# A change to a kernel

A Trainium2 kernel in raw Bass. Each change is traced through the code before it is run; then its result is given, and at the end why.

## The inputs

From the reference program:

~~~python
D_MODEL = 1024
BATCH = 1
SEQ = 256
DEPTH = 1
GRID_W = 64
CTX_LEN = 256
HEAD_DIM = 64
D_MIX = D_MODEL
NA_HEADS = (D_MIX // 2) // HEAD_DIM
NA_WIDTH = NA_HEADS * HEAD_DIM
NA_WIN_R = 8
NA_WIN_C = 16
DIFF_QK = HEAD_DIM
DIFF_V = 2 * DIFF_QK
DIFF_HEADS = (D_MIX - NA_WIDTH) // DIFF_V
DIFF_WIDTH = DIFF_HEADS * DIFF_V
DIFF_QK_WIDTH = 2 * DIFF_HEADS * DIFF_QK
QKV_WIDTH = 3 * NA_WIDTH + 2 * DIFF_QK_WIDTH + DIFF_WIDTH
Q_BLOCK = 128
ROPE_THETA = 10000.0
PEER_HEADS = 8
PEER_NKEYS = 128
PEER_EXPERTS = PEER_NKEYS * PEER_NKEYS
PEER_QDIM = 256
PEER_TOPK = 16
TOKEN_BLOCK = 128
N_MOD = 6
EPS = 1e-6
kernel_name = "hybrid_natten_diffattn_peer_block"
_drawn_inputs = setup_inputs
def setup_inputs(seed: int = 0) -> dict:
    key = jax.random.key(seed)
    ks = jax.random.split(key, 16)
    nrm = lambda k, shape, s: s * jax.random.normal(k, shape, jnp.float32)
    return {
        "x": nrm(ks[0], (BATCH, SEQ, D_MODEL), 1.0),
        "c": nrm(ks[1], (BATCH, D_MODEL), 1.0),
        "ctx": nrm(ks[2], (BATCH, CTX_LEN, D_MODEL), 1.0),
        "c_ctx": nrm(ks[3], (D_MODEL,), 1.0),
        "w_ada": nrm(ks[4], (DEPTH, D_MODEL, N_MOD * D_MODEL), 0.5 * D_MODEL ** -0.5),
        "b_ada": nrm(ks[5], (DEPTH, N_MOD * D_MODEL), 0.02),
        "g_norm": 1.0 + nrm(ks[6], (DEPTH, 4, D_MODEL), 0.02),
        "w_in": nrm(ks[7], (DEPTH, D_MODEL, QKV_WIDTH), D_MODEL ** -0.5),
        "na_rel_bias": nrm(ks[8], (DEPTH, NA_HEADS, 2 * NA_WIN_R - 1, 2 * NA_WIN_C - 1), 0.1),
        "diff_lambda": nrm(ks[9], (DEPTH, 4, DIFF_QK), 0.1),
        "diff_subln": 1.0 + nrm(ks[10], (DEPTH, DIFF_V), 0.02),
        "w_out": nrm(ks[11], (DEPTH, D_MIX, D_MODEL), D_MIX ** -0.5),
        "peer_wq": nrm(ks[12], (DEPTH, D_MODEL, PEER_HEADS * PEER_QDIM), D_MODEL ** -0.5),
        "peer_keys": nrm(ks[13], (DEPTH, PEER_HEADS, 2, PEER_NKEYS, PEER_QDIM // 2), (PEER_QDIM // 2) ** -0.5),
        "peer_u": nrm(ks[14], (DEPTH, PEER_EXPERTS, D_MODEL), D_MODEL ** -0.5),
        "peer_v": nrm(ks[15], (DEPTH, PEER_EXPERTS, D_MODEL), D_MODEL ** -0.5),
    }
def setup_inputs(seed=0):
    import zlib
    import numpy as np
    out = dict(_drawn_inputs(seed))
    spreads = {}
    factors = {'na_rel_bias': 3.813, 'diff_lambda': 2.72}
    for name, (base, spread) in spreads.items():
        noise = np.random.default_rng([zlib.crc32(name.encode()), seed]).standard_normal(out[name].shape)
        drawn = base * np.exp(spread * noise) if base else spread * noise
        out[name] = __import__('jax').numpy.asarray(drawn.astype(out[name].dtype))
    for name, factor in factors.items():
        out[name] = (out[name] * factor).astype(out[name].dtype)
    return out
~~~

## The kernel

This version passes the check below. Parts that the changes do not touch are left out, as marked.

~~~python
import concourse.bass as bass
from concourse import mybir
from contextlib import ExitStack, contextmanager
D = 1024
T = 256
CTX = 256
LC = T + CTX
P = 128
NC = D // P
HD = 64
GRID_W = 64
WIN_C = 16
WIN_R = 8
NA_HEADS = 8
DIFF_HEADS = 4
LAMBDA_INIT = 0.2
EPS = 1e-6
SCALE = HD ** -0.5
PH = 8
NK = 128
TOPK = 16
NMOD = 6
MASKED = -1e30
REMOVED = -3.0e38
PW = 1024
HALF = NK // 2
GATES0 = 84
KP0, QP0, VP0, WO0, WQ0, U0, V0 = 0, 8, 16, 24, 32, 48, 176
PIECES = 304
ADA_N = 256
ADA_BLOCKS = NMOD * D // ADA_N
ADA_FIRST = 2 * D // ADA_N
SH1, SC1, GT1, SH2, SC2, GT2 = (k * NC for k in range(NMOD))
C_ID, C_ONE, C_IOTA, C_PERM, C_SEL, C_I16, C_END = 0, 128, 256, 384, 512, 514, 530
S_B, S_G, S_LN, S_END = 0, 48, 80, 81
R_COS, R_SIN, R_MASK, R_LAM, R_END = 0, 256, 512, 768, 1024
class Steps:
    def __init__(self, eng, sem):
        self.eng, self.sem, self.n, self.local = eng, sem, 0, 0
    def add(self, ins):
        ins.then_inc(self.sem, 1)
        self.n = self.n + 1
        self.local += 1
    def wait(self):
        self.eng.wait_ge(self.sem, self.n)
    def link(self, ins):
        self.add(ins)
        self.wait()
    def drained(self):
        self.eng.drain()
@contextmanager
def repeat(eng, times, steps, per_time):
    base, local = steps.n, steps.local
    with eng.Fori(0, times) as i:
        steps.n = base + i * per_time
        yield i
    assert steps.local - local == per_time, (steps.local - local, per_time)
    steps.n = base + times * per_time
def program(nc, xT_d, cT_d, cst_d, small_d, tab_d, ada_d, bias_d, keys_d, stream_d, out_d):
    f32, f32r, u32 = mybir.dt.float32, mybir.dt.float32r, mybir.dt.uint32
    ALU = mybir.AluOpType
    ACT = mybir.ActivationFunctionType
    AX = mybir.AxisListType.X
    ds = bass.ds
    whole = ExitStack()
    with whole:
        def on(stack, name, shape, dt=f32):
            return stack.enter_context(nc.sbuf_tensor(name, shape, dt))
        def sem(name):
            return whole.enter_context(nc.semaphore(name))
        raw = on(whole, "raw", [P, 4, PW])
        hi = on(whole, "hi", [P, 2, PW], f32r)
        lo = on(whole, "lo", [P, 2, PW], f32r)
        x1T = on(whole, "x1T", [P, NC, T])
        cst = on(whole, "cst", [P, C_END])
        small = on(whole, "small", [P, S_END])
        mod = on(whole, "mod", [P, NMOD * NC, 2])
        gs = on(whole, "gs", [P, 2, NC, 2])
        gg = on(whole, "gg", [P, 2, NC])
        fin = on(whole, "fin", [P, 16])
        mhalf = on(whole, "mhalf", [P, 8])
        lng = on(whole, "lng", [P, 1])
        var = on(whole, "var", [P, 16])
        rms = on(whole, "rms", [P, 16])
        w_hi = on(whole, "w_hi", [P, 2, T], f32r)
        w_lo = on(whole, "w_lo", [P, 2, T], f32r)
        place1 = ExitStack()
        tok_hi = on(place1, "tok_hi", [P, NC, T], f32r)
        tok_lo = on(place1, "tok_lo", [P, NC, T], f32r)
        place1.close()
        x1n = on(whole, "x1n", [P, 2, D])
        ggB = on(whole, "ggB", [P, D])
        on(whole, "below_place2", [P, D])
        place2 = ExitStack()
        xT = on(place2, "xT", [P, NC, LC])
        kT = on(place2, "kT", [P, NC, LC])
        qraw = on(place2, "qraw", [P, 4, T])
        dvar = on(place2, "dvar", [P, 8])
        drms = on(place2, "drms", [P, 8])
        qz = on(place2, "qz", [P, 16, T])
        vN = on(place2, "vN", [P, 4, D])
        ada = on(place2, "ada", [P, 4, NC, ADA_N])
        cT = on(place2, "cT", [P, NC, 2])
        cS = on(place2, "cS", [P, NC, 32])
        rows = on(place2, "rows", [P, 2, ADA_N])
        turned = on(place2, "turned", [P, 2, T])
        diag = turned[:, :, :].rearrange("p a (b t) -> p (a b) t", t=P)
        rstd = on(place2, "rstd", [P, LC])
        tab = on(place2, "tab", [P, R_END])
        lamt = on(place2, "lamt", [P, 2, HD])
        lam = on(place2, "lam", [P, 4])
        mraw = on(place2, "mraw", [P, 4])
# ... lines 113 to 136 left out
        TAIL = 96
        late = ExitStack()
        on(late, "below_tail", [P, TAIL * T])
        sc = on(late, "sc", [P, 32, NK])
        sv = on(late, "sv", [P, 32, TOPK])
        si = on(late, "si", [P, 32, TOPK])
        work = on(late, "work", [P, 4, NK])
        m16 = on(late, "m16", [P, 4, TOPK])
        i16 = on(late, "i16", [P, 4, TOPK], u32)
        cand = on(late, "cand", [P, TOPK * TOPK])
        ab = on(late, "ab", [P, 2, TOPK], u32)
        abf = on(late, "abf", [P, 2, TOPK])
        eq = on(late, "eq", [P, 2, TOPK, TOPK])
        best = on(late, "best", [P, 2, PH, TOPK])
        ijs = on(late, "ijs", [P, 2, 2, PH, TOPK])
        gate = on(late, "gate", [P, 2 * PH, TOPK])
        gsum = on(late, "gsum", [P, 2 * PH])
        late.close()
        act_t = on(whole, "act_t", [P, NK, T])
        slot = on(whole, "slot", [P, 3, T])
        ohi = on(whole, "ohi", [P, 16, HALF])
        idx = on(whole, "idx", [P, 16])
        ghj = on(whole, "ghj", [P, 16, NK])
        fout = act_t[:, 0:16, :].rearrange("p (a c) t -> p a (c t)", a=4)
        PB = [whole.enter_context(nc.psum_tensor(f"PB{b}", [P, 512], f32)) for b in range(8)]
        x_loaded, c_loaded, cst_loaded, small_loaded, tab_loaded = map(
            sem, ["x_loaded", "c_loaded", "cst_loaded", "small_loaded", "tab_loaded"])
        bias_loaded, keys_loaded = sem("bias_loaded"), sem("keys_loaded")
        ada_first = [sem(f"ada_first{k}") for k in range(4)]
        ada_loaded = [sem(f"ada_loaded{k}") for k in range(4)]
        raw_loaded = [sem(f"raw_loaded{k}") for k in range(4)]
        hi_ready, lo_ready = sem("hi_ready"), sem("lo_ready")
        hi_used, piece_done = sem("hi_used"), sem("piece_done")
        dve_step, act_step, pool_step = sem("dve_step"), sem("act_step"), sem("pool_step")
        zeroed, silu_done = sem("zeroed"), sem("silu_done")
        xsq_done, xcol_done, xvar_ready, xrms_ready, xdiag_ready, xbc_done, xbc_copied = map(
            sem, ["xsq_done", "xcol_done", "xvar_ready", "xrms_ready", "xdiag_ready", "xbc_done", "xbc_copied"])
        xsum_ready, ysum_ready, x1sum_ready = map(sem, ["xsum_ready", "ysum_ready", "x1sum_ready"])
        ada_used, rows_ready, mod_summed, mod_ready = map(
            sem, ["ada_used", "rows_ready", "mod_summed", "mod_ready"])
        h_ready, h_hi_ready, h_lo_ready = sem("h_ready"), sem("h_hi_ready"), sem("h_lo_ready")
        kq_copied, v_copied = sem("kq_copied"), sem("v_copied")
        swapped, roped = sem("swapped"), sem("roped")
        lam_dot, lam_exp = sem("lam_dot"), sem("lam_exp")
        bias_ready = sem("bias_ready")
        scored, max_ready, exp_done, prob_ready = map(sem, ["scored", "max_ready", "exp_done", "prob_ready"])
        transposed, probT_ready, pv_done, att_copied = map(
            sem, ["transposed", "probT_ready", "pv_done", "att_copied"])
        dsq_done, dcol_done, dvar_ready, drms_ready, ddiag_ready, dbc_done, att_ready = map(
            sem, ["dsq_done", "dcol_done", "dvar_ready", "drms_ready", "ddiag_ready", "dbc_done", "att_ready"])
        tok_hi_ready, tok_lo_ready = sem("tok_hi_ready"), sem("tok_lo_ready")
        ysq_done, yg_ready, ycol_done, yvar_ready, yrms_ready, ydiag_ready, ybc_done, x1_ready = map(
            sem, ["ysq_done", "yg_ready", "ycol_done", "yvar_ready", "yrms_ready", "ydiag_ready", "ybc_done",
                  "x1_ready"])
        x1sq_done, x1col_done, x1var_ready, x1rms_ready, x1diag_ready, x1bc_done, h2_ready = map(
            sem, ["x1sq_done", "x1col_done", "x1var_ready", "x1rms_ready", "x1diag_ready", "x1bc_done",
                  "h2_ready"])
        q_copied, s_done, s_copied = sem("q_copied"), sem("s_done"), sem("s_copied")
        act_done = sem("act_done")
        best_ready, gexp_done, gate_ready, slotT_done, slot_ready = map(
            sem, ["best_ready", "gexp_done", "gate_ready", "slotT_done", "slot_ready"])
        ohi_ready, ghj_ready, gate_done, weighted = map(sem, ["ohi_ready", "ghj_ready", "gate_done", "weighted"])
        final_rows, final_rows_copied = sem("final_rows"), sem("final_rows_copied")
        w_hi_ready, w_lo_ready = sem("w_hi_ready"), sem("w_lo_ready")
        ftile_done, fsq_done, fvar_ready, frms_ready, y_ready, out_ready, out_stored = map(
            sem, ["ftile_done", "fsq_done", "fvar_ready", "frms_ready", "y_ready", "out_ready", "out_stored"])
        ident = cst[:, C_ID:C_ID + P]
        ones = cst[:, C_ONE:C_ONE + P]
        iota = cst[:, C_IOTA:C_IOTA + P]
        perm = cst[:, C_PERM:C_PERM + P]
        sel = cst[:, C_SEL:C_SEL + 2]
        iota16 = cst[:, C_I16:C_I16 + TOPK]
        units = [("d", h, t) for h in range(DIFF_HEADS) for t in range(2)]
        units += [("n", h, t) for h in range(NA_HEADS) for t in range(2)]
        maps_of, k = [], 0
        for kind, _, _ in units:
            n = 2 if kind == "d" else 1
            maps_of.append(list(range(k, k + n)))
            k += n
        N_UNITS = len(units)
        N_AHEADS = DIFF_HEADS + NA_HEADS
        def ada_bank(b):
            return 5 if b < ADA_FIRST and b % 2 else 6
        ATT_ORDER = [4, 5, 6, 7, 0, 1, 2, 3]
        unit_of_map = [u for u, ks in enumerate(maps_of) for _ in ks]
        QUADS = T // 4
        TWELVE_AT = [0, 1, 3, 4, 6, 7, 9, 10, 12]
        EIGHT_AT = [0, 2, 3, 5, 6, 7, 8]
        block = whole.enter_context(nc.Block())
        @block.sync
        def _(sp):
            def load(n, k):
                sp.dma_start(raw[:, k, :], stream_d[ds(n, 1), :, :].rearrange("a p w -> p (a w)")
                             ).then_inc(raw_loaded[k], 16)
            sp.wait_ge(ada_loaded[1], 16)
            for k in range(4):
                load(k, k)
            with sp.Fori(1, PIECES // 4) as i:
                for k in range(4):
                    sp.wait_ge(lo_ready, 4 * i + k - 3)
                    load(4 * i + k, k)
            for k in range(4):
                sp.wait_ge(out_ready, k + 1)
                sp.dma_start(out_d[0, (k // 2) * P:(k // 2 + 1) * P, (k % 2) * 512:(k % 2 + 1) * 512],
                             fout[:, k, 0:512]).then_inc(out_stored, 16)
            sp.wait_ge(out_stored, 64)
        @block.gpsimd
        def _(pool):
            own = Steps(pool, pool_step)
            def load_ada(b, k):
                pool.dma_start(ada[:, k, :, :],
                               ada_d[ds(b, 1), :, :].rearrange("a p (c n) -> p (a c) n", c=NC)
                               ).then_inc(ada_loaded[k], 16)
            def inverse_root(out, of, ready, count, done):
                pool.wait_ge(ready, count)
                nc.gpsimd.tensor_tensor(out, of, mhalf[:, 0:out.shape[1]], ALU.pow).then_inc(done, 1)
            own.link(nc.gpsimd.memset(mhalf[:, :], -0.5))
            for k in range(4):
                pool.wait_ge(ada_used, k + 1)
                load_ada(4 + k, k)
                if k == 1:
                    inverse_root(rms[:, 0:4], var[:, 0:4], xvar_ready, 4, xrms_ready)
            with pool.Fori(2, ADA_BLOCKS // 4) as i:
                for k in range(4):
                    pool.wait_ge(ada_used, 4 * i + k - 3)
                    load_ada(4 * i + k, k)
            pool.wait_ge(ada_used, ADA_BLOCKS)
            pool.dma_start(bias, bias_d).then_inc(bias_loaded, 16)
            pool.wait_ge(bias_loaded, 16)
            pool.wait_ge(tab_loaded, 16)
            nc.gpsimd.tensor_tensor(bias, bias, tab[:, None, R_MASK:R_MASK + T].to_broadcast([P, 16, T]),
                                    ALU.add).then_inc(bias_ready, 1)
            for d in range(DIFF_HEADS):
                inverse_root(drms[:, 2 * d:2 * d + 2], dvar[:, 2 * d:2 * d + 2], dvar_ready, 2 * d + 2, drms_ready)
            inverse_root(rms[:, 4:6], var[:, 4:6], yvar_ready, 2, yrms_ready)
            inverse_root(rms[:, 6:8], var[:, 6:8], x1var_ready, 2, x1rms_ready)
            pool.wait_ge(x1_ready, 4)
            pool.wait_ge(pv_done, N_AHEADS)
            pool.dma_start(keys[:, :, :], keys_d).then_inc(keys_loaded, 16)
            pool.wait_ge(slot_ready, 3)
            def one_hot(q, part, b):
                own.add(nc.gpsimd.tensor_copy(idx[:, 4 * b:4 * b + 4], slot[:, 0, ds(4 * q, 4)]))
                own.drained()
                for e in range(4 * b, 4 * b + 4):
                    nc.gpsimd.tensor_scalar(ohi[:, e, :], iota[:, HALF * part:HALF * (part + 1)], idx[:, e:e + 1],
                                            None, ALU.is_equal).then_inc(ohi_ready, 1)
            for part in range(2):
                for b in range(4):
                    if part:
                        pool.wait_ge(gate_done, QUADS - 3 + b)
                    one_hot(b, part, b)
                with repeat(pool, QUADS // 4 - 1, own, 4) as i:
                    for b in range(4):
                        pool.wait_ge(gate_done, QUADS * part + 4 * i + b + 1)
                        one_hot(4 * i + b + 4, part, b)
            inverse_root(rms[:, 8:10], fin[:, 4:6], fvar_ready, 1, frms_ready)
            pool.wait_ge(final_rows_copied, 6)
            for g in range(4):
                pool.wait_ge(y_ready, g + 1)
                nc.gpsimd.tensor_tensor(fout[:, g, 0:512], fout[:, g, 0:512],
                                        x1n[:, g // 2, (g % 2) * 512:(g % 2 + 1) * 512],
                                        ALU.add).then_inc(out_ready, 1)
        @block.scalar
        def _(act):
            def hi_of(m, turn, k):
                act.wait_ge(raw_loaded[k], 16 * turn + 16)
                if not (isinstance(m, int) and m < 2):
                    act.wait_ge(hi_used, m - 1)
                    act.wait_ge(lo_ready, m - 1)
                nc.scalar.copy(hi[:, k % 2, :], raw[:, k, :]).then_inc(hi_ready, 1)
            def lead(n):
                m = n + 2
                if m < PIECES:
                    hi_of(m, m // 4, m % 4)
# ... lines 311 to 329 left out
            for c in range(NC):
                act.wait_ge(h_ready, c + 1)
                nc.scalar.copy(h_hi[:, c, :], xn[:, c, :]).then_inc(h_hi_ready, 1)
            with act.Fori(0, 2) as i:
                for k in range(4):
                    n = 4 * i + k
                    hi_of(n + 2, i + (k + 2) // 4, (k + 2) % 4)
                    act.wait_ge(piece_done, n + 1)
                    nc.scalar.copy(kT[:, ds(n, 1), :].rearrange("p a t -> p (a t)"),
                                   PB[4 + k % 2][:, :]).then_inc(kq_copied, 1)
            act.wait_ge(zeroed, 2)
            for n in range(QP0, VP0):
                lead(n)
                act.wait_ge(piece_done, n + 1)
                src = PB[4 + n % 2]
                if n < QP0 + 4:
# ... lines 346 to 350 left out
            for g in range(2):
                for n in range(VP0 + 4 * g, VP0 + 4 * g + 4):
                    lead(n)
                act.wait_ge(piece_done, VP0 + 4 * g + 4)
                for tt in range(4):
                    nc.scalar.copy(vN[:, tt, 512 * g:512 * g + 512], PB[tt][:, :]).then_inc(v_copied, 1)
            act.wait_ge(lam_dot, 1)
            nc.scalar.activation(lam[:, 0:2], lam[:, 2:4], ACT.Exp).then_inc(lam_exp, 1)
            def exps(u):
                for k in maps_of[u]:
                    act.wait_ge(max_ready, k + 1)
                    if k >= 4:
                        act.wait_ge(prob_ready, unit_of_map[k - 4] + 1)
                    nc.scalar.activation(prob_e[:, k % 4, :], PB[k % 4][:, :], ACT.Exp,
                                         bias=nmax[:, k % 4:k % 4 + 1],
                                         scale=SCALE if units[u][0] == "d" else 1.0,
                                         accum_out=rsum[:, k % 4:k % 4 + 1]).then_inc(exp_done, 1)
            def attention_hi(first, last):
                for i in range(first, last):
                    if i < 4:
                        act.wait_ge(att_ready, i + 1)
                    else:
                        act.wait_ge(att_copied, DIFF_HEADS + 2 * (i - 3))
                    c = ATT_ORDER[i]
                    nc.scalar.copy(tok_hi[:, c, :], attf[:, c, :]).then_inc(tok_hi_ready, 1)
            exps(0)
            for u in range(N_UNITS):
                if u + 1 < N_UNITS:
                    exps(u + 1)
                act.wait_ge(transposed, u + 1)
                head, tile = u // 2, u % 2
                if head >= 2:
                    act.wait_ge(pv_done, head - 1)
                nc.scalar.copy(probT[:, head % 2, :, tile * P:(tile + 1) * P],
                               PB[4 + u % 2][:, :].rearrange("p (c q) -> p c q", c=4)
                               ).then_inc(probT_ready, 1)
# ... lines 387 to 398 left out
            for b in range(4):
                lead(WO0 + 2 * b)
                lead(WO0 + 2 * b + 1)
                act.wait_ge(piece_done, WO0 + 2 * b + 2)
                nc.scalar.activation(ysq[:, 2 * b:2 * b + 2, :].rearrange("p a t -> p (a t)"), PB[b][:, :],
                                     ACT.Square).then_inc(ysq_done, 1)
# ... lines 405 to 416 left out
            act.wait_ge(tok_lo_ready, 2 * NC)
            with act.Fori(0, 4) as i:
                for k in range(4):
                    n = WQ0 + 4 * i + k
                    hi_of(n + 2, WQ0 // 4 + i + (k + 2) // 4, (k + 2) % 4)
                    act.wait_ge(piece_done, n + 1)
                    nc.scalar.copy(qT[:, ds(4 * i + k, 1), :].rearrange("p a t -> p (a t)"),
                                   PB[6 + k % 2][:, 0:T]).then_inc(q_copied, 1)
# ... lines 425 to 428 left out
            def gelus(first, last):
                with act.Fori(first // 4, last // 4) as i:
                    for k in range(4):
                        n = U0 + 4 * i + k
                        hi_of(n + 2, U0 // 4 + i + (k + 2) // 4, (k + 2) % 4)
                        act.wait_ge(piece_done, n + 1)
                        nc.scalar.activation(act_t[:, ds(4 * i + k, 1), :].rearrange("p a t -> p (a t)"),
                                             PB[k % 2][:, 0:T], ACT.Gelu).then_inc(act_done, 1)
            gelus(0, GATES0 - 4)
            for n in range(U0 + GATES0 - 4, U0 + GATES0):
                lead(n)
                act.wait_ge(piece_done, n + 1)
                nc.scalar.activation(act_t[:, n - U0, :], PB[n % 2][:, 0:T], ACT.Gelu).then_inc(act_done, 1)
                if n == U0 + GATES0 - 4:
                    act.wait_ge(best_ready, 1)
                    nc.scalar.activation(gate[:, :, :], gate[:, :, :], ACT.Exp).then_inc(gexp_done, 1)
# ... lines 445 to 447 left out
            def weight_hi(i, k):
                nc.scalar.copy(w_hi[:, k % 2, :], act_t[:, ds(i, 1), :].rearrange("p a t -> p (a t)")
                               ).then_inc(w_hi_ready, 1)
            def value_step(m, turn, k):
                hi_of(m + 2, turn + (k + 2) // 4, (k + 2) % 4)
                act.wait_ge(piece_done, m + 1)
                weight_hi(m - V0 + 2, k)
            weight_hi(0, 0)
            weight_hi(1, 1)
            with act.Fori(V0 // 4, V0 // 4 + 15) as turn:
                for k in range(4):
                    value_step(4 * turn + k, turn, k)
            for n in range(V0 + 60, V0 + 68):
# ... lines 461 to 464 left out
                if g >= 0:
# ... lines 466 to 468 left out
                    nc.scalar.copy(dst, PB[4 + g % 2][:, :]).then_inc(final_rows_copied, 1)
            with act.Fori(V0 // 4 + 17, PIECES // 4 - 1) as turn:
                for k in range(4):
                    value_step(4 * turn + k, turn, k)
# ... lines 473 to 479 left out
        def _(dve):
            own = Steps(dve, dve_step)
            v = nc.vector
            def lo_of(m, k):
                dve.wait_ge(hi_ready, m + 1)
                if not (isinstance(m, int) and m < 2):
                    dve.wait_ge(piece_done, m - 1)
                v.tensor_tensor(lo[:, k % 2, :], raw[:, k, :], hi[:, k % 2, :].bitcast(f32),
                                ALU.subtract).then_inc(lo_ready, 1)
            def lead(n):
                if n + 2 < PIECES:
                    lo_of(n + 2, (n + 2) % 4)
            v.memset(cS[:, :, :], 0.0).then_inc(zeroed, 1)
            v.memset(qz[:, :, :], 0.0).then_inc(zeroed, 1)
            def modulation(first, last):
                own.link(v.tensor_tensor(mod[:, first:last, :],
                                         PB[7][:, 2 * first:2 * last].rearrange("p (c m) -> p c m", m=2),
                                         small[:, S_B + first:S_B + last, None].to_broadcast([P, last - first, 2]),
                                         ALU.add))
            def ada_rows(b):
                dve.wait_ge(ada_used, b + 1)
                if b >= 2:
                    dve.wait_ge(mod_summed, b - 1)
                v.tensor_copy(rows[:, b % 2, :], PB[ada_bank(b)][:, 0:ADA_N]).then_inc(rows_ready, 1)
            def add_squares(squares, b, ready):
                dve.wait_ge(ready, b + 1)
                own.link(v.tensor_tensor(squares[:, 0:2, :], squares[:, 0:2, :], squares[:, 2 * b:2 * b + 2, :],
                                         ALU.add))
            def fold_squares(squares, ready):
                v.tensor_tensor(squares[:, 0, :], squares[:, 0, :], squares[:, 1, :], ALU.add).then_inc(ready, 1)
# ... lines 510 to 514 left out
            def mean_squares(out, sums, n, ready):
                v.tensor_scalar(out, sums, 1.0 / n, EPS, ALU.mult, ALU.add).then_inc(ready, 1)
            def on_diagonal(columns, done, count, ready):
                dve.wait_ge(done, count)
                for e in range(columns.shape[1]):
                    ins = v.tensor_scalar(diag[:, e, :], ident, columns[:, e:e + 1], None, ALU.mult)
                ins.then_inc(ready, 1)
# ... lines 522 to 531 left out
            for b in range(6, ADA_FIRST):
                ada_rows(b)
            lo_of(0, 0)
            lo_of(1, 1)
            dve.wait_ge(mod_summed, ADA_FIRST)
            dve.wait_ge(small_loaded, 16)
# ... lines 538 to 541 left out
            def h_rest(c):
                dve.wait_ge(h_ready, c + 1)
                dve.wait_ge(h_hi_ready, c + 1)
                v.tensor_tensor(h_lo[:, c, :], xn[:, c, :], h_hi[:, c, :].bitcast(f32),
                                ALU.subtract).then_inc(h_lo_ready, 1)
            for c in range(NC):
                for s in range(2):
# ... lines 549 to 575 left out
            for n in range(KP0, QP0):
                lead(n)
                ada_rows(ADA_FIRST + n)
            with dve.Fori(QP0 // 4, VP0 // 4) as i:
                for k in range(4):
                    lo_of(4 * i + k + 2, (k + 2) % 4)
            dve.wait_ge(tab_loaded, 16)
            dve.wait_ge(kq_copied, 12)
# ... lines 584 to 597 left out
            own.add(v.tensor_scalar(lng[:, :], small[:, S_LN:S_LN + 1], 1.0 - LAMBDA_INIT, None, ALU.mult))
            pairs = tab[:, R_LAM:R_LAM + 4 * HD].rearrange("p (a b d) -> p a b d", a=2, b=2)
            own.link(v.tensor_tensor(lamt[:, :, :], pairs[:, :, 0, :], pairs[:, :, 1, :], ALU.mult))
            v.tensor_reduce(lam[:, 2:4], lamt[:, :, :], AX, ALU.add).then_inc(lam_dot, 1)
            dve.wait_ge(lam_exp, 1)
            own.link(v.tensor_tensor(lam[:, 2:3], lam[:, 1:2], lam[:, 0:1], ALU.subtract))
            own.link(v.tensor_scalar(lam[:, 2:3], lam[:, 2:3], -LAMBDA_INIT, None, ALU.add))
            def maxima(u):
                for k in maps_of[u]:
                    dve.wait_ge(scored, k + 1)
                    if units[u][0] == "d":
                        own.link(v.tensor_reduce(mraw[:, k % 4:k % 4 + 1], PB[k % 4][:, :], AX, ALU.max, negate=True))
                        v.tensor_scalar(nmax[:, k % 4:k % 4 + 1], mraw[:, k % 4:k % 4 + 1], SCALE, None,
                                        ALU.mult).then_inc(max_ready, 1)
                    else:
                        v.tensor_reduce(nmax[:, k % 4:k % 4 + 1], PB[k % 4][:, :], AX, ALU.max,
                                        negate=True).then_inc(max_ready, 1)
            def probabilities(u):
                ks = [k % 4 for k in maps_of[u]]
                dve.wait_ge(exp_done, maps_of[u][-1] + 1)
                if u >= 2:
                    dve.wait_ge(transposed, u - 1)
                for k in ks:
                    own.add(v.reciprocal(rinv[:, k:k + 1], rsum[:, k:k + 1]))
                own.wait()
                if units[u][0] == "d":
                    a, b = ks
                    own.link(v.tensor_tensor(rinv[:, b:b + 1], rinv[:, b:b + 1], lam[:, 2:3], ALU.mult))
                    own.link(v.tensor_scalar(prob_e[:, b, :], prob_e[:, b, :], rinv[:, b:b + 1], None, ALU.mult))
                    v.scalar_tensor_tensor(prob[:, u % 2, :], prob_e[:, a, :], rinv[:, a:a + 1], prob_e[:, b, :],
                                           ALU.mult, ALU.add).then_inc(prob_ready, 1)
                else:
                    a, = ks
                    v.tensor_scalar(prob[:, u % 2, :], prob_e[:, a, :], rinv[:, a:a + 1], None,
                                    ALU.mult).then_inc(prob_ready, 1)
            def copy_head(head):
                dve.wait_ge(pv_done, head + 1)
                if head < DIFF_HEADS:
                    dst, src = attf[:, 4 + head, :], PB[6 + head % 2][:, 0:T]
                else:
                    h = head - DIFF_HEADS
                    part = slice(HD * (h % 2), HD * (h % 2) + HD)
                    dst, src = attf[part, h // 2, :], PB[6 + head % 2][part, 0:T]
                v.tensor_copy(dst, src).then_inc(att_copied, 1)
            def attention_lo(first, last):
                for i in range(first, last):
                    dve.wait_ge(tok_hi_ready, i + 1)
                    c = ATT_ORDER[i]
                    v.tensor_tensor(tok_lo[:, c, :], attf[:, c, :], tok_hi[:, c, :].bitcast(f32),
                                    ALU.subtract).then_inc(tok_lo_ready, 1)
            maxima(0)
            for u in range(N_UNITS):
                if u + 1 < N_UNITS:
                    maxima(u + 1)
                probabilities(u)
                if u >= 3 and u % 2:
                    copy_head((u - 3) // 2)
                if u in (4, 6, 8, 10):
# ... lines 656 to 699 left out
            def h2_rest(c):
                dve.wait_ge(tok_hi_ready, NC + c + 1)
                v.tensor_tensor(tok_lo[:, c, :], ytmp[:, c, :], tok_hi[:, c, :].bitcast(f32),
                                ALU.subtract).then_inc(tok_lo_ready, 1)
            own.add(v.tensor_tensor(ytmp[:, 0, :], x1T[:, 0, :], PB[5][:, 0:T], ALU.mult))
            for c in range(NC):
                own.wait()
                if c + 1 < NC:
                    own.add(v.tensor_tensor(ytmp[:, c + 1, :], x1T[:, c + 1, :], PB[5][:, 0:T], ALU.mult))
                v.tensor_scalar(ytmp[:, c, :], ytmp[:, c, :], gs[:, 1, c, 0:1], mod[:, SH2 + c, 0:1],
                                ALU.mult, ALU.add).then_inc(h2_ready, 1)
                if c >= 2:
                    h2_rest(c - 2)
            h2_rest(NC - 2)
            h2_rest(NC - 1)
            with dve.Fori(WQ0 // 4, U0 // 4) as i:
                for k in range(4):
                    lo_of(4 * i + k + 2, (k + 2) % 4)
            def top16(values, between):
                rs = range(len(values))
                own.drained()
                for r in rs:
                    own.add(v.max(m16[:, r, 0:8], values[r]))
                between()
                own.drained()
                for r in rs:
                    own.add(v.max_index(i16[:, r, 0:8], m16[:, r, 0:8], values[r]))
                for r in rs:
                    own.add(v.match_replace(values[r], m16[:, r, 0:8], values[r], REMOVED))
                between()
                own.drained()
                for r in rs:
                    own.add(v.max(m16[:, r, 8:16], values[r]))
                between()
                own.drained()
                for r in rs:
                    own.add(v.max_index(i16[:, r, 8:16], m16[:, r, 8:16], values[r]))
            def pieces(n, ks):
                ks = iter(ks)
                def one():
                    k = next(ks, None)
                    if k is not None:
                        lo_of(n + 2 + k, (k + 2) % 4)
                return one
            dve.wait_ge(s_copied, 8)
            with repeat(dve, 8, own, 1 + 4 * 5 + 2) as i:
                one = pieces(U0 + 4 * i, range(4))
                one()
                own.add(v.tensor_copy(work[:, :, :], sc[:, ds(4 * i, 4), :]))
                top16([work[:, r, :] for r in range(4)], one)
                own.wait()
                own.add(v.tensor_copy(sv[:, ds(4 * i, 4), :], m16[:, :, :]))
                own.add(v.tensor_copy(si[:, ds(4 * i, 4), :], i16[:, :, :]))
            own.wait()
            for tile in range(2):
                with repeat(dve, 2, own, 4 * 13) as i:
                    for e in range(4):
                        h = 4 * i + e
                        row = 16 * tile + 2 * h
                        n = U0 + 32 + 24 * tile + 12 * i
                        one = pieces(n, range(3 * e, 3 * e + 3))
                        first = sv[:, ds(row, 1), :].rearrange("p a n -> p (a n)")
                        second = sv[:, ds(row + 1, 1), :].rearrange("p a n -> p (a n)")
                        own.add(v.tensor_tensor(cand[:, :].rearrange("p (a b) -> p a b", b=TOPK),
                                                first[:, :, None].to_broadcast([P, TOPK, TOPK]),
                                                second[:, None, :].to_broadcast([P, TOPK, TOPK]), ALU.add))
                        top16([cand[:, :]], one)
                        own.wait()
                        own.add(v.tensor_copy(best[:, tile, ds(h, 1), :].rearrange("p a n -> p (a n)"), m16[:, 0, :]))
                        own.add(v.tensor_scalar(ab[:, 0, :], i16[:, 0, :], 4, None, ALU.logical_shift_right))
                        own.link(v.tensor_scalar(ab[:, 1, :], i16[:, 0, :], TOPK - 1, None, ALU.bitwise_and))
                        own.link(v.tensor_copy(abf[:, :, :], ab[:, :, :]))
                        own.link(v.tensor_tensor(eq[:, :, :, :], abf[:, :, :, None].to_broadcast([P, 2, TOPK, TOPK]),
                                                 iota16[:, None, None, :].to_broadcast([P, 2, TOPK, TOPK]),
                                                 ALU.is_equal))
                        own.link(v.tensor_tensor(eq[:, :, :, :], eq[:, :, :, :],
                                                 si[:, ds(row, 2), None, :].to_broadcast([P, 2, TOPK, TOPK]),
                                                 ALU.mult))
                        own.add(v.tensor_reduce(ijs[:, tile, :, ds(h, 1), :].rearrange("p s a n -> p s (a n)"),
                                                eq[:, :, :, :], AX, ALU.add))
            own.wait()
            all_best = best[:, :, :, :].rearrange("p t h k -> p (t h) k")
            v.tensor_tensor(gate[:, :, :], all_best, all_best[:, :, 0:1].to_broadcast([P, 2 * PH, TOPK]),
                            ALU.subtract).then_inc(best_ready, 1)
            lead(U0 + GATES0 - 4)
            lead(U0 + GATES0 - 3)
            dve.wait_ge(gexp_done, 1)
            own.link(v.tensor_reduce(gsum[:, :], gate[:, :, :], AX, ALU.add))
            own.link(v.reciprocal(gsum[:, :], gsum[:, :]))
            v.tensor_tensor(gate[:, :, :], gate[:, :, :], gsum[:, :, None].to_broadcast([P, 2 * PH, TOPK]),
                            ALU.mult).then_inc(gate_ready, 1)
            lead(U0 + GATES0 - 2)
            lead(U0 + GATES0 - 1)
            dve.wait_ge(slotT_done, 1)
            for s in range(3):
                src = PB[2] if s < 2 else PB[3]
                v.tensor_copy(slot[:, s, :], src[:, (s % 2) * T:(s % 2 + 1) * T]).then_inc(slot_ready, 1)
            def gate_rows(q, b):
                for e in range(4):
                    v.tensor_scalar(ghj[:, 4 * b + e, :], iota, slot[:, 1, ds(4 * q + e, 1)],
                                    slot[:, 2, ds(4 * q + e, 1)], ALU.is_equal, ALU.mult).then_inc(ghj_ready, 1)
            def weigh(q, part, b):
                dve.wait_ge(gate_done, QUADS * part + q + 1)
                cells = act_t[:, HALF * part:HALF * (part + 1), ds(4 * q, 4)].rearrange("p i t -> p t i")
                v.tensor_tensor(cells, PB[4 + b][:, 0:4 * HALF].rearrange("p (t i) -> p t i", t=4), cells,
                                ALU.mult).then_inc(weighted, 1)
            def quad(q, part, b, ahead=True):
                weigh(q, part, b)
                if ahead:
                    gate_rows(q + 4, b)
            dve.wait_ge(slot_ready, 3)
            for b in range(4):
                gate_rows(b, b)
            with dve.Fori(0, 5) as i:
                for k in range(8):
                    lo_of(U0 + GATES0 + 8 * i + k + 2, (k + 2) % 4)
                    for e in range(TWELVE_AT[k], TWELVE_AT[k + 1]):
                        quad(12 * i + e, 0, e % 4)
            for k in range(4):
                lead(U0 + NK - 4 + k)
                quad(QUADS - 4 + k, 0, k, ahead=False)
            def weight_lo(i, k):
                dve.wait_ge(w_hi_ready, i + 1)
                v.tensor_tensor(w_lo[:, k % 2, :], act_t[:, ds(i, 1), :].rearrange("p a t -> p (a t)"),
                                w_hi[:, k % 2, :].bitcast(f32), ALU.subtract).then_inc(w_lo_ready, 1)
            def value_step(m, k):
                lo_of(m + 2, (k + 2) % 4)
                dve.wait_ge(piece_done, m + 1)
                weight_lo(m - V0 + 2, k)
            weight_lo(0, 0)
            weight_lo(1, 1)
            for b in range(4):
                dve.wait_ge(gate_done, QUADS - 3 + b)
                gate_rows(b, b)
            with dve.Fori(0, 14) as i:
                for k in range(4):
                    value_step(V0 + 4 * i + k, k)
                    quad(4 * i + k, 1, k)
            for k in range(8):
                value_step(V0 + 56 + k, k % 4)
                if k < 6:
                    for e in range(EIGHT_AT[k], EIGHT_AT[k + 1]):
                        quad(56 + e, 1, e % 4, ahead=e < 4)
            with dve.Fori(V0 // 4 + 16, PIECES // 4 - 1) as turn:
                for k in range(4):
                    value_step(4 * turn + k, k)
# ... lines 846 to 858 left out
        def _(pe):
            mm = nc.tensor.matmul
            hi_c = hi[:, :, :].rearrange("p s (c n) -> p s c n", n=P)
            lo_c = lo[:, :, :].rearrange("p s (c n) -> p s c n", n=P)
            def weights_piece(n, k, right_hi, right_lo, out, order=range(NC), right_ready=None):
                pe.wait_ge(hi_ready, n + 1)
                for i, c in enumerate(order):
                    if right_ready:
# ... lines 867 to 870 left out
                last.then_inc(hi_used, 1)
                pe.wait_ge(lo_ready, n + 1)
                for i, c in enumerate(order):
                    last = mm(out, lo_c[:, k % 2, c, :], right_hi[:, c, :], start=False, stop=(i == NC - 1))
                last.then_inc(piece_done, 1)
            def ada_block(b, k):
                pe.wait_ge(*(ada_first[k], 16) if b < 4 else (ada_loaded[k], 16 * (b // 4)))
                if b >= 2:
                    pe.wait_ge(rows_ready, b - 1 if b < ADA_FIRST else b)
                for c in range(NC):
                    g = c % 4
                    last = mm(PB[ada_bank(b)][32 * g:32 * g + 32, 0:ADA_N], cS[:, c, :], ada[:, k, c, :],
                              start=(c < 4), stop=(c >= 4))
                last.then_inc(ada_used, 1)
            def ada_sum(b):
                pe.wait_ge(rows_ready, b + 1)
                for e in range(ADA_N // P):
                    col = 2 * (b * (ADA_N // P) + e)
                    last = mm(PB[7][:, col:col + 2], rows[:, b % 2, e * P:(e + 1) * P], sel, start=True, stop=True)
                last.then_inc(mod_summed, 1)
# ... lines 891 to 895 left out
            def column_sums(tiles, bank, squares, ready, done):
                pe.wait_ge(ready, 1)
                for tt in range(tiles):
                    mm(PB[bank + tt][:, 0:1], squares[:, 0, tt * P:(tt + 1) * P], ones[:, 0:1],
                       start=True, stop=True).then_inc(done, 1)
            def broadcast(out, n, ready, done):
                pe.wait_ge(ready, 1)
                mm(out[:, 0:n], ones, diag[:, 0:n // P, :].rearrange("p a t -> p (a t)"), start=True,
                   stop=True).then_inc(done, 1)
# ... lines 905 to 921 left out
            ada_sum(QP0 + ADA_FIRST - 1)
            with pe.Fori(QP0 // 2, VP0 // 2) as i:
                for k in range(2):
                    pe.wait_ge(kq_copied, 2 * i + k - 1)
                    weights_piece(2 * i + k, k, h_hi[:, :, 0:T], h_lo[:, :, 0:T], PB[4 + k][:, 0:T])
            def exchange(g):
                pe.wait_ge(kq_copied, 16)
                if g >= 2:
                    pe.wait_ge(roped, g - 1)
                for e in range(2):
                    j = 2 * (g % 2) + e
                    last = mm(PB[4 + g % 2][:, e * T:(e + 1) * T], perm, kT[:, j, 0:T] if g < 2 else qraw[:, j, :],
                              start=True, stop=True)
                last.then_inc(swapped, 1)
            for g in range(2):
                for p in range(4):
                    n = VP0 + 4 * g + p
                    wide = [t[:, n % 2, :].rearrange("p (c n) -> p c n", c=2) for t in (hi, lo)]
                    pe.wait_ge(hi_ready, n + 1)
                    for tt in range(4):
                        if p == 0 and g:
                            pe.wait_ge(v_copied, tt + 1)
                        for e in range(2):
# ... lines 945 to 949 left out
                    last.then_inc(hi_used, 1)
                    pe.wait_ge(lo_ready, n + 1)
                    for tt in range(4):
                        for e in range(2):
                            c = 2 * p + e
                            last = mm(PB[tt][:, :], h_hi[:, c, tt * P:(tt + 1) * P], wide[1][:, e, :],
                                      start=False, stop=(c == NC - 1))
                    last.then_inc(piece_done, 1)
                    if g == 0 and p in (0, 3):
                        exchange(p // 3 * 2)
                        exchange(p // 3 * 2 + 1)
# ... lines 961 to 965 left out
            def scores(u):
                kind, head, tile = units[u]
                for m, k in enumerate(maps_of[u]):
                    if k >= 4:
# ... lines 970 to 974 left out
                    else:
                        chunk, q = 4 + head // 2, 2 * DIFF_HEADS + head
                    left = qz[:, q, tile * P:(tile + 1) * P]
                    if kind == "d":
                        last = mm(out[:, :], left, kT[:, chunk, :], start=True, stop=True)
                    else:
                        mm(out[:, T:LC], left, kT[:, chunk, T:LC], start=True, stop=True)
                        mm(out[:, 0:T], left, kT[:, chunk, 0:T], start=True, stop=False)
                        pe.wait_ge(bias_ready, 1)
                        last = mm(out[:, 0:T], ident, bias[:, 2 * head + tile, :], start=False, stop=True)
                    last.then_inc(scored, 1)
            def attend(head):
# ... lines 987 to 1009 left out
            for u in range(N_UNITS):
# ... lines 1011 to 1026 left out
                if u in (7, 9, 11, 13):
# ... lines 1028 to 1031 left out
                    mm(PB[6 + (d + 1) % 2][:, 0:T], ones, diag[:, 0:2, :].rearrange("p a t -> p (a t)"),
                       start=True, stop=True).then_inc(dbc_done, 1)
                if u >= 2 and u % 2 == 0:
                    attend(u // 2 - 1)
            attend(N_AHEADS - 1)
# ... lines 1037 to 1047 left out
            for k in range(2):
                weights_piece(WQ0 + k, k, tok_hi[:, :, :], tok_lo[:, :, :], PB[6 + k][:, 0:T],
                              right_ready=None if k else ((tok_hi_ready, NC), (tok_lo_ready, NC)))
            with pe.Fori(1, 8) as i:
                for k in range(2):
                    pe.wait_ge(q_copied, 2 * i + k - 1)
# ... lines 1054 to 1056 left out
            for g in range(8):
                if g >= 4:
                    pe.wait_ge(s_copied, g - 3)
                for e in range(4):
                    row = 4 * g + e
                    tile, hp = row // 16, row % 16
                    last = mm(PB[g % 4][:, e * NK:(e + 1) * NK], qT[:, hp, tile * P:(tile + 1) * P],
                              keys[:, hp, :], start=True, stop=True)
                last.then_inc(s_done, 1)
            def expert_rows(first, last):
                with pe.Fori(first // 2, last // 2) as i:
                    for k in range(2):
                        expert_row(2 * i + k, k)
            def expert_row(i, k):
                pe.wait_ge(act_done, i - 1)
                weights_piece(U0 + i, k, tok_hi[:, :, :], tok_lo[:, :, :], PB[k % 2][:, 0:T])
            def gate_quad(q, part, b):
                if not (isinstance(q, int) and q < 4 and not part):
                    pe.wait_ge(weighted, QUADS * part + q - 3)
                for e in range(4):
                    pe.wait_ge(ohi_ready, T * part + 4 * q + e + 1)
                    pe.wait_ge(ghj_ready, T * part + 4 * q + e + 1)
                    last = mm(PB[4 + b][:, e * HALF:(e + 1) * HALF], ghj[:, 4 * b + e, :], ohi[:, 4 * b + e, :],
                              start=True, stop=True)
                last.then_inc(gate_done, 1)
            pe.wait_ge(s_copied, 8)
            for k in range(2):
                weights_piece(U0 + k, k, tok_hi[:, :, :], tok_lo[:, :, :], PB[k][:, 0:T])
            expert_rows(2, GATES0)
            pe.wait_ge(gate_ready, 1)
            for s in range(3):
                for tile in range(2):
                    if s < 2:
                        src = ijs[:, tile, s, :, :].rearrange("p h k -> p (h k)")
# ... lines 1091 to 1109 left out
            def final_row(g):
                if g >= 2:
                    pe.wait_ge(final_rows_copied, g - 1)
                for e in range(4):
                    c = 4 * (g % 2) + e
                    out = PB[4 + g % 2][:, e * P:(e + 1) * P]
                    if g < 4:
                        last = nc.tensor.transpose(out, x1T[:, c, (g // 2) * P:(g // 2 + 1) * P], ident)
                    else:
                        last = mm(out, gg[:, 1, c:c + 1].to_broadcast([P, P]), ident, start=True, stop=True)
                last.then_inc(final_rows, 1)
            def value_piece(n, i, k, first=False):
                wide = [t[:, k, :].rearrange("p (c n) -> p c n", c=2) for t in (hi, lo)]
                pe.wait_ge(hi_ready, n + 1)
                pe.wait_ge(w_hi_ready, i + 1)
                pe.wait_ge(w_lo_ready, i + 1)
# ... lines 1126 to 1130 left out
                last.then_inc(hi_used, 1)
                pe.wait_ge(lo_ready, n + 1)
                for tt in range(2):
                    for e in range(2):
                        last = mm(PB[2 * tt + e][:, :], w_hi[:, k, tt * P:(tt + 1) * P], wide[1][:, e, :],
                                  start=False, stop=False)
                last.then_inc(piece_done, 1)
            def last_piece(k):
                wide = [t[:, k, :].rearrange("p (c n) -> p c n", c=2) for t in (hi, lo)]
                for ready, count in ((hi_ready, PIECES), (lo_ready, PIECES), (w_hi_ready, NK), (w_lo_ready, NK)):
                    pe.wait_ge(ready, count)
                for tt in range(2):
                    for w, right in ((w_hi, 0), (w_lo, 0), (w_hi, 1)):
                        for e in range(2):
                            last = mm(PB[2 * tt + e][:, :], w[:, k, tt * P:(tt + 1) * P], wide[right][:, e, :],
                                      start=False, stop=(right == 1))
                    last.then_inc(ftile_done, 1)
            def value_row(i, k):
                value_piece(V0 + i, i, k % 2)
# ... lines 1150 to 1196 left out
def kernel(**inputs):
# ... lines 1198 to 1201 left out
    def columns(w):
        return w.reshape(NC, P, -1, P).transpose(2, 1, 0, 3).reshape(-1, P, PW)
    def wide(w):
        return w.reshape(4, 2, P, 512).transpose(0, 2, 1, 3).reshape(4, P, PW)
# ... lines 1206 to 1232 left out
    args = [nc.dram_tensor(k, x.shape, mybir.dt.float32, kind="ExternalInput").ap() for k, x in arrays.items()]
    out = nc.dram_tensor("out_dram", (1, T, D), mybir.dt.float32, kind="ExternalOutput").ap()
# ... lines 1235 to 1238 left out
~~~

## The check

Each version is built for the chip and then run in the instruction-level simulator with its race detector on. The run must end, and the outputs must be finite and agree with the reference within bounds. A version can fail by a data race, a semaphore race, a deadlock, NaN or inf, wrong values, a read of memory that it has not written, or a refusal by the build. The simulator fills memory that was never written with NaN and refuses most reads of bytes that still belong to an earlier tile.

## Change 1, to the kernel above

~~~diff
--- before.py
+++ after.py
@@ -79,6 +79,7 @@
         gg = on(whole, "gg", [P, 2, NC])
         fin = on(whole, "fin", [P, 16])
         mhalf = on(whole, "mhalf", [P, 8])
+        passed = on(whole, "passed", [P, 1])
         lng = on(whole, "lng", [P, 1])
         var = on(whole, "var", [P, 16])
         rms = on(whole, "rms", [P, 16])
@@ -165,7 +166,7 @@
         ada_first = [sem(f"ada_first{k}") for k in range(4)]
         ada_loaded = [sem(f"ada_loaded{k}") for k in range(4)]
         raw_loaded = [sem(f"raw_loaded{k}") for k in range(4)]
-        hi_ready, lo_ready = sem("hi_ready"), sem("lo_ready")
+        hi_ready, lo_ready, pool_lo_ready = sem("hi_ready"), sem("lo_ready"), sem("pool_lo_ready")
         hi_used, piece_done = sem("hi_used"), sem("piece_done")
         dve_step, act_step, pool_step = sem("dve_step"), sem("act_step"), sem("pool_step")
         zeroed, silu_done = sem("zeroed"), sem("silu_done")
@@ -219,6 +220,7 @@
             return 5 if b < ADA_FIRST and b % 2 else 6
         ATT_ORDER = [4, 5, 6, 7, 0, 1, 2, 3]
         unit_of_map = [u for u, ks in enumerate(maps_of) for _ in ks]
+        SELECT = 80
         QUADS = T // 4
         TWELVE_AT = [0, 1, 3, 4, 6, 7, 9, 10, 12]
         EIGHT_AT = [0, 2, 3, 5, 6, 7, 8]
@@ -273,6 +275,13 @@
             pool.wait_ge(x1_ready, 4)
             pool.wait_ge(pv_done, N_AHEADS)
             pool.dma_start(keys[:, :, :], keys_d).then_inc(keys_loaded, 16)
+            with pool.Fori(0, SELECT // 4) as i:
+                for k in (3, 5):
+                    m = U0 + 4 * i + k
+                    pool.wait_ge(hi_ready, m + 1)
+                    pool.wait_ge(piece_done, m - 1)
+                    nc.gpsimd.tensor_tensor(lo[:, k % 2, :], raw[:, k % 4, :], hi[:, k % 2, :].bitcast(f32),
+                                            ALU.subtract).then_inc(pool_lo_ready, 1)
             pool.wait_ge(slot_ready, 3)
             def one_hot(q, part, b):
                 own.add(nc.gpsimd.tensor_copy(idx[:, 4 * b:4 * b + 4], slot[:, 0, ds(4 * q, 4)]))
@@ -734,16 +743,19 @@
                 own.drained()
                 for r in rs:
                     own.add(v.max_index(i16[:, r, 8:16], m16[:, r, 8:16], values[r]))
-            def pieces(n, ks):
+            def pieces(pairs, ks):
                 ks = iter(ks)
                 def one():
                     k = next(ks, None)
-                    if k is not None:
-                        lo_of(n + 2 + k, (k + 2) % 4)
+                    if k is not None and k % 2:
+                        dve.wait_ge(pool_lo_ready, pairs + (k + 1) // 2)
+                        v.memset(passed[:, :], 0.0).then_inc(lo_ready, 1)
+                    elif k is not None:
+                        lo_of(U0 + 2 * pairs + 2 + k, (k + 2) % 4)
                 return one
             dve.wait_ge(s_copied, 8)
             with repeat(dve, 8, own, 1 + 4 * 5 + 2) as i:
-                one = pieces(U0 + 4 * i, range(4))
+                one = pieces(2 * i, range(4))
                 one()
                 own.add(v.tensor_copy(work[:, :, :], sc[:, ds(4 * i, 4), :]))
                 top16([work[:, r, :] for r in range(4)], one)
@@ -756,8 +768,7 @@
                     for e in range(4):
                         h = 4 * i + e
                         row = 16 * tile + 2 * h
-                        n = U0 + 32 + 24 * tile + 12 * i
-                        one = pieces(n, range(3 * e, 3 * e + 3))
+                        one = pieces(16 + 12 * tile + 6 * i, range(3 * e, 3 * e + 3))
                         first = sv[:, ds(row, 1), :].rearrange("p a n -> p (a n)")
                         second = sv[:, ds(row + 1, 1), :].rearrange("p a n -> p (a n)")
                         own.add(v.tensor_tensor(cand[:, :].rearrange("p (a b) -> p a b", b=TOPK),
~~~

### Trace

1. The diff, hunk by hunk.
 - `passed`, SBUF [P, 1] f32, is added after `mhalf`, in `whole`.
 - A semaphore `pool_lo_ready` is added.
 - `SELECT = 80` is added.
 - The Pool stream gains a `Fori(0, 20)` between the keys DMA and `pool.wait_ge(slot_ready, 3)`. It writes `lo[:, 1, :]` from `raw` and `hi`.
 - `pieces(pairs, ks)` keeps `lo_of` for even k. For odd k it waits on `pool_lo_ready` and puts the `lo_ready` increment on a memset of `passed`.
 - The two callers pass `2 * i` and `16 + 12 * tile + 6 * i`.

2. Space for `passed`. After the overlays, the whole-life tensors up to `w_lo` take 16384 + 3·8192 + 2120 + 324 + 384 + 128 + 64 + 64 + 32 + 4 + 128 + 4096 = 48304 bytes. `x1n`, `ggB` and `below_place2` bring 64688. `act_t` 131072, `slot` 3072, `ohi` 4096, `idx` 64 and `ghj` 8192 bring 211184. The Trainium skill, in SBUF, gives about 208 KiB usable, so about 1,600 remain. The new 4 bytes fit, as do 32 if the tensor is padded. The place2 total depends partly on left-out lines, but grows by the same small amount. Relative overlays are unchanged: `place1` is 16384 bytes and so is `x1n` + `ggB` + `below_place2`.

3. Do Pool and DVE agree on the pieces? In the old code, slot k of a trip handled n + 2 + k.
 - First loop, i = 0: the odd k values 1 and 3 give U0+3 and U0+5. Pool trip 0 gives m = 51 and 53, and DVE waits for 1 and 2.
 - i = 7: DVE waits for 15 and 16; pieces are U0+31 and U0+33. Pool trip 7 gives 48+28+3 = 79 and 81, the same pieces.
 - Tile 0, i = 0: pairs = 16, old n = U0+32, and U0 + 2·16 matches. k = 1, 3, …, 11 waits for 17 to 22, with pieces U0+35 to U0+45. The 17th Pool piece is U0+3+2·16 = U0+35.
 - Tile 1, i = 1: pairs = 34, k = 11 waits for 40, with piece U0+68+13 = U0+81. Pool trip 19 ends at U0+76+5 = U0+81.
 Pool makes exactly 40 increments. The following `lead(U0 + GATES0 - 4)` handles U0+82, so there is neither gap nor repeat.

4. Slots. U0 = 48 is a multiple of 4. For k = 3 the raw slot is 3; for k = 5 it is 5 % 4 = 1. Pieces 51 and 53 modulo 4 give 3 and 1. `k % 2` is 1 for both, matching odd pieces in `hi` and `lo`. DVE keeps the even pieces in slot 0, for example k = 2: U0+4, raw slot 0.

5. Can PE read `lo` before Pool has finished? PE does `pe.wait_ge(lo_ready, n + 1)`. Only DVE increments `lo_ready`, in piece order. For piece 51 the increment sits on `v.memset(passed...)`, behind `dve.wait_ge(pool_lo_ready, 1)`, itself attached to the Pool subtraction. The chain is Pool completion, DVE wait, memset completion, PE wait. The Trainium skill, in PSUM, states that engine-attached updates fire on completion and that the VectorE queue is strict FIFO. The handoff therefore orders the bytes and keeps the count unambiguous.

6. Can Pool overwrite `lo` slot 1 too early? For m = 51 it waits `piece_done` ≥ 50, so piece 49 is finished on PE, and DVE's earlier write of piece 49 precedes that. For m = 53 it waits ≥ 52, which needs PE to have taken piece 51, which needs Pool's first write. Later, DVE writes U0+83 only after `piece_done` ≥ U0+82, behind PE's use of Pool's U0+81. Every write-after-read and write-after-write pair is joined through PE.

7. Are Pool's inputs stable? `hi_ready` ≥ m + 1 comes from ACT after its own `raw_loaded` wait, so both `raw` and `hi` are valid. SP reloads a raw slot for piece m + 4 only at `lo_ready` ≥ m + 1. ACT rewrites `hi` for piece m + 2 after `lo_ready` ≥ m + 1 and `hi_used` ≥ m + 1. Both `lo_ready` waits include the memset for m, and with it Pool's read. The left-out PE lines still end with the printed `hi_used` and `piece_done` increments.

8. Is the repeated memset of one cell an unordered write pair? In the select loop, k = 1 is called after the first maxima and k = 3 after the second. `own.drained()` stands between them, and again before k = 1 of the next trip. In the candidate loop every `between()` is followed by `own.drained()`; e = 0 issues k = 0, 1, 2 and e = 1 issues 3, 4, 5. Odd calls never adjoin without a drain. Nobody reads `passed`, so no unwritten read arises.

9. Does Pool now block something? The keys DMA is issued before the new loop. Piece 51 needs `hi_ready` 52 and `piece_done` 50. ACT reaches `hi_of(51)` in the gelu trip for n = 49, needing `lo_ready` 50. DVE has supplied that: `Fori(8, 12)` ends with `lo_of(49)`. PE can finish piece 49 from the same count. At the end, U0+81 needs `piece_done` U0+80, that is `lo_ready` U0+80, which DVE signals with U0+79, at k = 9. `hi_of(U0+81)` runs in the last gelus trip, n = U0+79. Nothing there waits for `slot_ready`. Pool then reaches its old wait, before DVE raises `slot_ready`, which also comes after `pool_lo_ready` 40. No cycle forms.

10. Step accounting. `repeat` asserts `own.local` growth. The memset and `lo_of` both bypass `own.add`, so 1 + 4·5 + 2 and 4·13 still hold. The expressions `2 * pairs` and `pairs + (k + 1) // 2` are linear in the loop value. `16 * turn + 16` with `turn = U0 // 4 + i` already has that nested form.

11. Operand legality. Pool's operands are all SBUF, where GpSimd has access. The subtraction has the shape and dtypes of `lo_of`: f32 minus bitcast f32 into f32r. Pool owns its native partitions for each element, so there is no cross-core reading. The Trainium skill does not say whether GpSimd treats an f32r output differently from VectorE; nothing printed distinguishes them. Port contention with VectorE only delays, by the skill's lock description.

12. Forecast. The riskiest new access is Pool's write to `lo[:, 1, :]`, consumed by PE under a count raised by another engine. The line `dve.wait_ge(pool_lo_ready, pairs + (k + 1) // 2)` closes it, with `pool.wait_ge(piece_done, m - 1)` closing the reuse side. Piece numbers, waits and space all agree, so the version is expected to pass; the residual doubt is the builder's view of the f32r output on GpSimd.

Verdict before the run: it passes the check (chance of passing: 88 in 100).

### Result

The version passed the check.

## Why change 1 passed

A near version failed with a semaphore race:

~~~text
SemaphoreRace: DVE (I-2936) increments semaphore 120:lo_ready from 130 to 131 and is not ordered after SP (I-7927)'s wait for it >= 130, which can be met by Pool (I-214) (incremented it to 130) and also by this update: on hardware the wait may pass after either.
~~~

From that version to this one (the hunks that bear on the fault; 2 others are left out):

~~~diff
--- before.py
+++ after.py
@@ -166,5 +167,5 @@
         ada_loaded = [sem(f"ada_loaded{k}") for k in range(4)]
         raw_loaded = [sem(f"raw_loaded{k}") for k in range(4)]
-        hi_ready, lo_ready = sem("hi_ready"), sem("lo_ready")
+        hi_ready, lo_ready, pool_lo_ready = sem("hi_ready"), sem("lo_ready"), sem("pool_lo_ready")
         hi_used, piece_done = sem("hi_used"), sem("piece_done")
         dve_step, act_step, pool_step = sem("dve_step"), sem("act_step"), sem("pool_step")
@@ -280,7 +281,6 @@
                     pool.wait_ge(hi_ready, m + 1)
                     pool.wait_ge(piece_done, m - 1)
-                    pool.wait_ge(lo_ready, m)
                     nc.gpsimd.tensor_tensor(lo[:, k % 2, :], raw[:, k % 4, :], hi[:, k % 2, :].bitcast(f32),
-                                            ALU.subtract).then_inc(lo_ready, 1)
+                                            ALU.subtract).then_inc(pool_lo_ready, 1)
             pool.wait_ge(slot_ready, 3)
             def one_hot(q, part, b):
@@ -744,15 +744,17 @@
                 for r in rs:
                     own.add(v.max_index(i16[:, r, 8:16], m16[:, r, 8:16], values[r]))
-            def pieces(n, ks):
-                ks = iter(k for k in ks if k % 2 == 0)
+            def pieces(pairs, ks):
+                ks = iter(ks)
                 def one():
                     k = next(ks, None)
-                    if k is not None:
-                        dve.wait_ge(lo_ready, n + 2 + k)
-                        lo_of(n + 2 + k, (k + 2) % 4)
+                    if k is not None and k % 2:
+                        dve.wait_ge(pool_lo_ready, pairs + (k + 1) // 2)
+                        v.memset(passed[:, :], 0.0).then_inc(lo_ready, 1)
+                    elif k is not None:
+                        lo_of(U0 + 2 * pairs + 2 + k, (k + 2) % 4)
                 return one
             dve.wait_ge(s_copied, 8)
             with repeat(dve, 8, own, 1 + 4 * 5 + 2) as i:
-                one = pieces(U0 + 4 * i, range(4))
+                one = pieces(2 * i, range(4))
                 one()
                 own.add(v.tensor_copy(work[:, :, :], sc[:, ds(4 * i, 4), :]))
~~~

Every consumer of the split pieces counts one semaphore, `lo_ready`, so the place most likely to break was the handover between Pool and DVE. In this version Pool signals `.then_inc(pool_lo_ready, 1)`. DVE passes `dve.wait_ge(pool_lo_ready, pairs + (k + 1) // 2)` and then raises `lo_ready` through `v.memset(passed[:, :], 0.0)`. All `lo_ready` increments therefore come from DVE, in piece order.

The near version let Pool raise `lo_ready` itself. The message's Pool increment to 130 is piece 129, that is U0+81, the last Pool piece. DVE's 130 to 131 is piece 130, from `lead(U0 + GATES0 - 4)`. That `lo_of` waits for `hi_ready` 131 and `piece_done` 129 only. Neither needs Pool's piece 129, since `hi_of(130)` asks for `lo_ready` 129. The wait `dve.wait_ge(lo_ready, n + 2 + k)` stood only inside `pieces`. SP's wait for 130 guards the reload of raw slot 1 with piece 133, and either update could meet it.

Here the wait for 40 on `pool_lo_ready`, at k = 11 of the last trip, precedes that `lead`. The rule is that an increment which could also meet a wait must be ordered after it or after the increments that the wait counted; the message reports a break of it. That an engine-attached increment means completion comes from the Trainium skill's PSUM page.

The trace in hindsight. The forecast was right. Step 5 decided it: only DVE raises `lo_ready`, behind a wait on Pool's own count. Step 3 supports it with the recounted 40 increments and piece U0+81, followed by U0+82 from `lead`. Step 2's sum of 211184 bytes recounts, but the place2 remark rests on left-out allocation lines; the pass settles that the space fits. Step 7 relied partly on left-out PE lines. The doubt in step 11 about an f32r output on GpSimd is settled for the build and the simulator; on a chip it is not run.

To carry over. When part of an ordered series of counted increments moves to a second engine, check the first increment after the shared section too: it must be ordered after the other engine's last one or after each wait that it could also meet, or one engine must make all the increments.
